# A change to a kernel

A Trainium2 kernel in raw Bass. Each change is traced through the code before it is run; then its result is given, and at the end why.

## The inputs

From the reference program:

~~~python
D_MODEL = 1024
BATCH = 1
SEQ = 1024
DEPTH = 1
DEC_BATCH = 8
DEC_SEQ = 8
PAST_LEN = 2048
PAGE_SIZE = 128
H_ATT = 8
DH_ATT = 64
H_IDX = 8
D_IDX = 64
TOPK_MAX = 256
Q_BLOCK = 128
LRU_W = 512
LRU_BLOCKS = 8
LRU_BS = LRU_W // LRU_BLOCKS
CONV_W = 4
LRU_C = 8.0
H_MEM = 4
DH_MEM = 128
N_MEM = 256
D_FF = 2816
N_BRANCH = 3
EPS = 1e-6
IN_SIZES = (H_ATT * DH_ATT, H_ATT * DH_ATT, H_ATT * DH_ATT, H_IDX * D_IDX, D_IDX, H_IDX,
            LRU_W, LRU_W, H_MEM * DH_MEM, N_BRANCH * D_MODEL)
D_IN = sum(IN_SIZES)
kernel_name = "hybrid_dsa_rglru_memxattn_macaron_step"
~~~

The reference program's inputs, by name, type and shape:

~~~text
x_prompt: float32 [1, 1024, 1024]
x_sample: float32 [8, 8, 1024]
cache_k: float32 [1, 160, 128, 8, 64]
cache_v: float32 [1, 160, 128, 8, 64]
cache_kidx: float32 [1, 160, 128, 64]
page_table: int32 [8, 16]
cache_mem_k: float32 [1, 8, 256, 4, 128]
cache_mem_v: float32 [1, 8, 256, 4, 128]
state_conv: float32 [1, 8, 3, 512]
state_h: float32 [1, 8, 512]
mem_prompt: float32 [1, 256, 1024]
norm_ffn1_g: float32 [1, 1024]
w_ffn1_in: float32 [1, 1024, 5632]
w_ffn1_out: float32 [1, 2816, 1024]
norm_mix_g: float32 [1, 1024]
w_in: float32 [1, 1024, 6728]
q_norm_g: float32 [1, 64]
k_norm_g: float32 [1, 64]
w_attn_o: float32 [1, 512, 1024]
conv_w: float32 [1, 4, 512]
conv_b: float32 [1, 512]
lru_wa: float32 [1, 8, 64, 64]
lru_ba: float32 [1, 512]
lru_wi: float32 [1, 8, 64, 64]
lru_bi: float32 [1, 512]
lru_lambda: float32 [1, 512]
w_lru_o: float32 [1, 512, 1024]
norm_mem_g: float32 [1, 1024]
w_mem_kv: float32 [1, 1024, 1024]
mem_q_norm_g: float32 [1, 128]
mem_k_norm_g: float32 [1, 128]
w_mem_o: float32 [1, 512, 1024]
w_out: float32 [1, 1024, 1024]
norm_ffn2_g: float32 [1, 1024]
w_ffn2_in: float32 [1, 1024, 5632]
w_ffn2_out: float32 [1, 2816, 1024]
~~~

## The kernel

This version passes the check below. Parts that the changes do not touch are left out, as marked.

~~~python
from contextlib import ExitStack, contextmanager
import numpy as np
import concourse.bass as bass
from concourse import mybir
F32 = mybir.dt.float32
F32R = mybir.dt.float32r
BF16 = mybir.dt.bfloat16
I32 = mybir.dt.int32
ALU = mybir.AluOpType
ACT = mybir.ActivationFunctionType
AX = mybir.AxisListType
P = 128
# ... lines 13 to 18 left out
KT = D // P
# ... lines 20 to 30 left out
LRU_W = 512
LT = LRU_W // P
# ... lines 33 to 36 left out
CH = [(0, 364), (364, 362), (726, 362)]
# ... lines 38 to 47 left out
class Memory:
    def __init__(self, nc):
        self.nc = nc
        self.n = 0
# ... lines 52 to 64 left out
AT_W = AT_H + 2 * KT * NT * 4
AT_C = AT_W + 9 * 4096
# ... lines 67 to 72 left out
        for sem, value in job["needs"]:
# ... lines 74 to 91 left out
OPS = 7
B11, T2, B21, T3, T1, T4, B22 = range(OPS)
T_PLACE = {T1: 1, T2: 2, T4: 3, T3: 4}
HI_ORDER = (B11, T1, B21, T2, B22, T4, T3)
LO_ORDER = (B11, T1, T2, B21, T3, T4, B22)
PLAIN_ORDER = (B11, T2, B21, T3, T1, T4, B22)
class Operands:
# ... lines 99 to 104 left out
    def __init__(self, sem, mem, bank, bank_t, x, gain, ones, ident, tag, first_bank, small, hi_order=HI_ORDER, lo_order=LO_ORDER):
        self.bank, self.bank_t, self.x, self.gain, self.ones, self.ident = bank, bank_t, x, gain, ones, ident
        self.first_bank = first_bank
        self.hi_order, self.lo_order = (hi_order, HI_ORDER), (lo_order, LO_ORDER)
        self.f, self.r = [], []
        for s, (t0, w) in enumerate(HV):
            self.f.append(mem.at(f"op_f{s}{tag}", [P, 2 * OPS, 4, w], F32, AT_H + self.BASE[s]))
            self.r.append(mem.at(f"op_r{s}{tag}", [P, 2 * OPS, 4, w], F32R, AT_H + self.BASE[s]))
        self.diag = mem.at(f"op_diag{tag}", [P, 5, P], F32, AT_A + 60416)
        self.rs = mem.at(f"op_rs{tag}", [P, 2, 288], F32, AT_A + 15872)
        self.root = mem.at(f"op_root{tag}", [P, 9], F32, small)
        self.eps = mem.at(f"op_eps{tag}", [P, 1], F32, small + 64)
        self.rooted, self.inverted, self.eps_set = sem(f"op_rooted{tag}"), sem(f"op_inverted{tag}"), sem(f"op_eps_set{tag}")
        self.diag_made, self.spread, self.rs_copied = sem(f"op_diag_made{tag}"), sem(f"op_spread{tag}"), sem(f"op_rs_copied{tag}")
        self.scaled, self.mixed, self.high = sem(f"op_scaled{tag}"), sem(f"op_mixed{tag}"), sem(f"op_high{tag}")
        self.low = sem(f"op_low{tag}")
# ... lines 121 to 143 left out
    def dve_diag(self, dve, s, tiles=None):
# ... lines 145 to 148 left out
        for t in tiles or range(first, last):
            w = TT[t][1]
            dve.tensor_scalar(self.diag[0:w, t - first, 0:w], self.ident[0:w, 0:w], self.root[0:w, t:t + 1], None,
# ... lines 152 to 170 left out
    def wait_free(self, eng, s, slot):
        if s and slot in self.FREED_BY:
            f = self.feed
            eng.wait_ge(f.multiplied, f.after(2 * f.G - 1, self.FREED_BY[slot]))
# ... lines 175 to 204 left out
    def low_part(self, eng, s, o):
        eng.wait_ge(self.high, OPS * s + self.hi_order[s].index(o) + 1)
# ... lines 207 to 216 left out
    def pe_wait(self, pe, s, o):
        pe.wait_ge(self.low, OPS * s + self.lo_order[s].index(o) + 1)
def products(pe, out, w_hi, w_lo, a_hi, a_lo, ks, start, stop, flip=False):
    n = len(ks)
    for i, (kw, ka) in enumerate(ks):
        for j, (w, a) in enumerate(((w_hi, a_hi), (w_hi, a_lo), (w_lo, a_hi))):
            left, right = (a(ka), w(kw)) if flip else (w(kw), a(ka))
# ... lines 224 to 229 stand in the diff
S_PLACE = {S1: 1, S2: 2, S3: 3, S4: 4}
BANK_OF = (0, 1, 0, 1, 3, 2, 3)
OPENS = (True, True, False, False, True, True, False)
FIRST = (0, 4, 1, 2, 3, 5, 6)
POSTS = 7
POST_OF = (1, 2, 3, 4, 4, 5, 6)
class Feed:
# ... lines 237 to 243 stand in the diff
        self.a_hi = mem.at(f"a_hi{tag}", [P, 2, 576], F32R, AT_A)
        self.a_lo = mem.at(f"a_lo{tag}", [P, 2, 576], F32R, AT_A + 4608)
        raw5 = mem.at(f"raw5{tag}", [P, 1024], F32, AT_A + 9216)
        self.sg = mem.at(f"sg{tag}", [P, 576], F32, AT_A + 18432)
        self.up = mem.at(f"up{tag}", [P, 576], F32, AT_A + 20736)
        more_hi = mem.at(f"more_hi{tag}", [P, 4, 512], F32R, AT_A + 23040)
        more_lo = mem.at(f"more_lo{tag}", [P, 4, 512], F32R, AT_A + 31232)
        raw3 = mem.at(f"raw3{tag}", [P, 2, 1024], F32, AT_A + 39424)
        self.sums = mem.at(f"sums{tag}", [P, 4, 512], F32, AT_A + 47872)
        self.s1 = mem.at(f"s1{tag}", [P, 288], F32, AT_A + 56064)
        self.u2 = mem.at(f"u2{tag}", [P, 288], F32, AT_A + 57216)
        self.u3 = mem.at(f"u3{tag}", [P, 288], F32, AT_A + 58368)
        self.raw = [raw[:, i, :] for i in range(3)] + [raw3[:, i, :] for i in range(2)] + [raw5[:, :]]
        self.ring_hi = [w_hi[:, i // 2, i % 2 * 512:(i % 2 + 1) * 512] for i in range(6)] + [more_hi[:, i, :]
                                                                                           for i in range(4)]
        self.ring_lo = [w_lo[:, i // 2, i % 2 * 512:(i % 2 + 1) * 512] for i in range(6)] + [more_lo[:, i, :]
                                                                                           for i in range(4)]
        self.loaded = [sem(f"unit_loaded{i}{tag}") for i in range(6)]
        self.high, self.low, self.combined = sem(f"piece_high{tag}"), sem(f"piece_low{tag}"), sem(f"combined{tag}")
        self.low_out, self.low_last = sem(f"out_low{tag}"), sem(f"last_low{tag}")
        self.multiplied, self.out_ready = sem(f"multiplied{tag}"), sem(f"out_ready{tag}")
        self.first_copied, self.posted, self.silu_done = sem(f"first_copied{tag}"), sem(f"posted{tag}"), sem(f"silu{tag}")
        self.prod_done, self.prod_high, self.prod_low = sem(f"prod{tag}"), sem(f"prod_high{tag}"), sem(f"prod_low{tag}")
        self.x_added = sem(f"x_added{tag}")
        self.win = w_in.rearrange("(k p) n -> p k n", p=P)
        self.wout = w_out.rearrange("(r p) n -> p r n", p=P)
        self.few_pairs = {self.ROUNDS - 1: (2, 4, 6)}
    def order(self, g):
        return self.start if g == 0 else FIRST if g == 2 * self.G else range(OPS)
    def after(self, g, n):
        return OPS * g + self.order(g).index(n) + 1
    def half(self, i):
        return i // self.G
    def piece(self, g, m):
        return PIECES * (g // 2) + OPS * (g % 2) + m
    def pairs(self, i):
        return self.few_pairs.get(i, (0, 2, 4, 6))
    def half_added(self, s):
        return KT * self.G * (s + 1)
# ... lines 283 to 289 left out
    def on_sp(self, sp, between):
        for i in range(self.ROUNDS):
            for u in range(6):
# ... lines 293 to 295 left out
                j = i % self.G
                if u < 4:
                    col = (u % 2) * D_FF + (2 * j + u // 2) * P
                    sp.dma_start(self.raw[u].rearrange("p (k n) -> p k n", k=KT),
                                 self.win[:, :, col:col + P]).then_inc(self.loaded[u], 16)
                else:
                    sp.dma_start(self.raw[u].rearrange("p (a n) -> p a n", a=1),
                                 self.wout[:, 2 * j + u - 4:2 * j + u - 3, :]).then_inc(self.loaded[u], 16)
    def source(self, p):
        i, n = divmod(p, PIECES)
        if n >= 14:
            q, r = divmod(n - 14, 2)
            return self.raw[4 + r][:, q * 512:(q + 1) * 512]
        t, m = divmod(n, OPS)
        if m in S_HOME:
            return self.sums[:, S_HOME[m], :]
        unit = self.raw[2 * t + (m == A22)]
        return unit[:, 0:512] if m == A11 else unit[:, 512:1024]
    def high_part(self, act, p):
        i, n = divmod(p, PIECES)
        if i >= self.ROUNDS:
            return
        t, m = divmod(n, OPS)
# ... lines 319 to 324 left out
        if p >= self.RING:
            i0, n0 = divmod(p - self.RING, PIECES)
            if n0 < 14:
                act.wait_ge(self.multiplied, self.after(2 * i0 + n0 // OPS, n0 % OPS))
            else:
                act.wait_ge(self.out_ready, KT * i0 + (4 if n0 < 16 else 8))
        act.copy(self.ring_hi[(p + self.turned) % self.RING], self.source(p)).then_inc(self.high, 1)
    def low_part(self, pool, p):
        pool.wait_ge(self.high, p + 1)
        pool.tensor_tensor(self.ring_lo[(p + self.turned) % self.RING], self.source(p), self.ring_hi[(p + self.turned) % self.RING].bitcast(F32),
                           ALU.subtract).then_inc(self.low, 1)
    def out_low_part(self, dve, i, n):
        p = PIECES * i + 2 * OPS + n
        dve.wait_ge(self.high, p + 1)
        dve.tensor_tensor(self.ring_lo[(p + self.turned) % self.RING], self.source(p), self.ring_hi[(p + self.turned) % self.RING].bitcast(F32),
                          ALU.subtract).then_inc(self.low_out, 1)
    def last_low_part(self, dve, i, t):
        p = PIECES * i + OPS * t + A22
        if i < self.ROUNDS:
            dve.wait_ge(self.high, p + 1)
            dve.tensor_tensor(self.ring_lo[(p + self.turned) % self.RING], self.source(p),
                              self.ring_hi[(p + self.turned) % self.RING].bitcast(F32),
                              ALU.subtract).then_inc(self.low_last, 1)
    def wait_low(self, eng, p):
        i, n = divmod(p, PIECES)
        if n in (A22, OPS + A22):
            eng.wait_ge(self.low_last, 2 * i + n // OPS + 1)
        elif n < 2 * OPS:
            eng.wait_ge(self.low, 2 * (OPS - 1) * i + n - (n > A22) - (n > OPS + A22) + 1)
        else:
            eng.wait_ge(self.low_out, 4 * i + n - 2 * OPS + 1)
    def on_pool(self, pool, between):
        for p in range(PIECES * self.ROUNDS):
            between(pool, p)
            if p % PIECES < 2 * OPS and p % PIECES not in (A22, OPS + A22):
                self.low_part(pool, p)
    def combine(self, dve, g, m):
        if g >= 2 * self.ROUNDS:
            return
        i, t = divmod(g, 2)
        gate, up = self.raw[2 * t], self.raw[2 * t + 1]
# ... lines 366 to 374 left out
                           S4: (a12, s(S2), ALU.subtract)}[m]
        dve.tensor_tensor(s(m), left, right, op).then_inc(self.combined, 1)
    def product(self, pe, g, n):
        i, t = divmod(g, 2)
        s = self.half(i)
# ... lines 380 to 385 stand in the diff
        if i and OPENS[n]:
            pair = 4 * t + (0 if n < 2 else 2)
            pairs = self.pairs(i - 1)
            if pair in pairs:
                pe.wait_ge(self.x_added, KT * (i - 1) + max(j for j in range(KT) if pairs[j % len(pairs)] == pair) + 1)
# ... lines 391 to 396 left out
        hi, lo = self.ring_hi[(p + self.turned) % self.RING], self.ring_lo[(p + self.turned) % self.RING]
# ... lines 398 to 400 left out
    def down(self, pe, i, hooks, after=None):
        s = self.half(i)
        w = HV[s][1]
        pairs = self.pairs(i)
        group = len(pairs)
        def part(j, c, r, start, stop):
            p = PIECES * i + 14 + 2 * (j // 4) + r
            hi, lo = self.ring_hi[(p + self.turned) % self.RING], self.ring_lo[(p + self.turned) % self.RING]
            return products(pe, self.bank[pairs[j % group] + c][:, 0:w],
# ... lines 410 to 414 left out
        for j in range(group):
            t, late = divmod(pairs[j], 4)
# ... lines 417 to 428 left out
        for j in range(group, KT):
            if j == 4:
                self.wait_low(pe, PIECES * i + 17)
            pe.wait_ge(self.x_added, KT * i + j - group + 1)
# ... lines 433 to 438 left out
    def on_pe(self, pe, hooks, after_down):
        for i in range(self.ROUNDS):
            for t in range(2):
                for place, n in enumerate(self.order(2 * i + t)):
                    hooks(pe, i, t, place)
                    self.product(pe, 2 * i + t, n)
            self.down(pe, i, hooks, after_down if i == self.ROUNDS - 1 else None)
# ... lines 446 to 468 left out
    def on_act(self, act, hooks, first_highs):
        for i in range(self.ROUNDS):
            turn = i == self.G - 1
            for t in range(2):
                g = 2 * i + t
                at = self.piece(g, 0) + self.RING
                for n in range(OPS):
# ... lines 476 to 537 left out
    def add(self, dve, i, j):
        s = self.half(i)
        t0, w = HV[s]
        pairs = self.pairs(i)
# ... lines 542 to 544 left out
        if i % self.G:
            dve.wait_ge(self.x_added, KT * (i - 1) + j + 1)
        dve.scalar_tensor_tensor(to, self.bank_t[:, b:b + 2, 0:w], 0.5, to, ALU.mult, ALU.add).then_inc(self.x_added, 1)
    def on_dve(self, dve, hooks, before_adds, after_add):
        ops = self.ops
# ... lines 550 to 615 left out
        ops, g = self.ops, 2 * i + 2
# ... lines 617 to 639 left out
        ops, s = self.ops, self.half(g // 2)
# ... lines 641 to 649 left out
        ops = self.ops
# ... lines 651 to 666 left out
def decoder_step(nc, I, O):
    ctx = ExitStack()
    with ctx:
        mem = Memory(nc)
        bank_t = ctx.enter_context(nc.psum_tensor("bank", [P, 8, 512], F32))
        bank = [bank_t[:, b, :] for b in range(8)]
        h_hi = mem.at("h_hi", [P, KT, NT], F32R, AT_H)
        h_lo = mem.at("h_lo", [P, KT, NT], F32R, AT_H + KT * NT * 4)
        raw = mem.at("raw", [P, 3, 1024], F32, AT_W)
        w_hi = mem.at("w_hi", [P, 3, 1024], F32R, AT_W + 3 * 4096)
        w_lo = mem.at("w_lo", [P, 3, 1024], F32R, AT_W + 6 * 4096)
        x = mem.at("x", [P, KT, NT], F32, AT_X)
        ident = mem.at("ident", [P, P], F32, AT_C)
# ... lines 680 to 697 left out
        with phase(nc) as sem:
            ops1 = Operands(sem, mem, bank, bank_t, x, column("g_ffn1", 0, KT), ones, ident, "_ffn1", 7, AT_C + 3808)
            feed1 = Feed(sem, mem, bank, bank_t, ops1, x, raw, w_hi, w_lo, I["w_ffn1_in"][0], I["w_ffn1_out"][0],
                         "_ffn1")
            (set_sp, set_between, set_pool, set_boxes, set_pe_hooks, set_act, set_act_hooks, set_dve,
             set_dve_hooks, set_first_highs) = setup_and_feed(nc, sem, mem, bank, feed1, x, ident, ones, ones_half, ident16, par, misc, I)
# ... lines 704 to 707 left out
            mix_sp, mix_pool, mix_pe, mix_act, mix_dve, mix_next, last_values = mixing_inputs(
                nc, sem, mem, bank, feed1, norm_mix, x, x_kept, h_hi, h_lo, raw, w_hi, w_lo, ident, I, O, scratch,
# ... lines 710 to 720 left out
            with nc.Block() as block:
                @block.sync
                def _(sp):
# ... lines 724 to 727 left out
                def _(pool):
# ... lines 729 to 733 left out
                def _(pe):
# ... lines 735 to 737 left out
                def _(act):
# ... lines 739 to 742 left out
                def _(dve):
# ... lines 744 to 754 left out
        with phase(nc) as sem:
            kh_sp, kh_pool, kh_pe, kh_act, kh_dve, kh_after = keys_and_heads(
                nc, sem, mem, bank, bank_t, ident, column, raw, w_hi, w_lo, qT, kT, qmT, mkT, mv, rq, gains, I, O, scratch,
                mix_next, m_hi, m_lo, last_values)
# ... lines 759 to 765 stand in the diff
             att_blocks) = attention(
                nc, sem, mem, bank, bank_t, ident, ident16, qT, kT, qmT, mkT, mv, rq, gains, bias, bias_s, rep, I, O, mg_tail,
                kh_after)
            (res_sp, res_between, res_pe_hooks, res_after_down, res_pe, res_act_hooks, res_act, res_dve) = results(
                nc, sem, mem, bank, feed2, x, ident, O)
# ... lines 771 to 779 left out
            with nc.Block() as block:
                @block.sync
                def _(sp):
# ... lines 783 to 788 left out
                def _(pool):
# ... lines 790 to 793 left out
                def _(pe):
# ... lines 795 to 800 left out
                def _(act):
# ... lines 802 to 807 left out
                def _(dve):
# ... lines 809 to 814 left out
def setup_and_feed(nc, sem, mem, bank, feed, x, ident, ones, ones_half, ident16, par, misc, I):
    ops = feed.ops
# ... lines 817 to 832 left out
    turned = sem("turned")
    evicted, late_evicted = sem("evicted"), sem("late_evicted")
# ... lines 835 to 857 left out
    def turn(pe, n):
# ... lines 859 to 868 left out
        mm.then_inc(turned, 1)
    def evict(eng, copy, n):
        job = jobs[n]
        eng.wait_ge(turned, n + 1)
# ... lines 873 to 894 left out
    def on_pool(pool):
        pool.memset(ident[:, :], 0.0).then_inc(cleared, 1)
# ... lines 897 to 919 left out
    def pe_hooks(pe, i, t, place):
# ... lines 921 to 926 left out
        elif 1 <= i < SPREAD and (t, place) == (0, 2):
            pe.wait_ge(feed.x_added, KT * i)
# ... lines 929 to 932 left out
        elif (i, t, place) == (SPREAD, 0, 2):
            pe.wait_ge(feed.x_added, KT * SPREAD)
# ... lines 935 to 1002 left out
def results(nc, sem, mem, bank, feed, x, ident, O):
    early = mem.at("rows_early", [P, D], F32, AT_A + 13312)
    rows = mem.at("rows", [P, 5, D], F32, AT_H)
    turned, evicted = sem("y_turned"), [sem("y_evicted_act"), sem("y_evicted_dve")]
# ... lines 1007 to 1015 left out
    def turn(pe, b, t, half):
# ... lines 1017 to 1019 left out
        mm.then_inc(turned, 1)
    def pe_hooks(pe, i, t, place):
        if t == 0 and FROM <= i < FROM + N0:
            if place == 1:
                pe.wait_ge(feed.x_added, KT * (i - 1) + 6)
# ... lines 1025 to 1033 left out
        for before in range(m - 1, -1, -1):
# ... lines 1035 to 1038 left out
    def after_down(pe, j):
        last = KT * (feed.ROUNDS - 1)
        if j == 5:
            pe.wait_ge(feed.x_added, last + 4)
        for m in {5: (0, 1), 6: (2, 3), 7: (4,)}.get(j, ()):
            late_turn(pe, m)
    def on_pe(pe):
        pe.wait_ge(feed.x_added, KT * feed.ROUNDS)
        for m in range(5, 10):
            late_turn(pe, m)
    def act_hooks(act, i, t, n):
        if t == 0 and n == 2 and FROM <= i < FROM + N0:
# ... lines 1051 to 1053 left out
            act.wait_ge(turned, i - FROM + 1)
            act.copy(early[:, half * 512:(half + 1) * 512], bank[2][:, :]).then_inc(evicted[0], 1)
    def late_evict(eng, copy, m, me):
        t, half = LATE[m]
        w = TT[t][1]
        if by[m] == me:
            eng.wait_ge(turned, N0 + m + 1)
# ... lines 1061 to 1082 left out
class NormBehind:
    EARLY_AT = 12
    SUM_AT = 19
    def __init__(self, sem, mem, bank, feed, x, gain, ones, hi, lo, tag):
        self.bank, self.feed, self.x, self.gain, self.ones, self.hi, self.lo = bank, feed, x, gain, ones, hi, lo
        self.sq = mem.at(f"nsq{tag}", [P, 3, CW], F32, AT_A + 13312)
        self.ss = mem.at(f"nss{tag}", [P, NT], F32, AT_A + 60416)
        self.rs = self.ss
        self.hn = mem.at(f"nhn{tag}", [P, 4, CW], F32, AT_A + 47872)
        self.eps = mem.at(f"neps{tag}", [P, 1], F32, AT_C + 4000)
        self.squared, self.added, self.summed = sem(f"squared{tag}"), sem(f"added{tag}"), sem(f"summed{tag}")
        self.rooted, self.inverted, self.normed = sem(f"rooted{tag}"), sem(f"inverted{tag}"), sem(f"normed{tag}")
        self.high, self.eps_set = sem(f"high{tag}"), sem(f"eps_set{tag}")
        self.low = [sem(f"low_even{tag}"), sem(f"low_odd{tag}")]
# ... lines 1097 to 1103 left out
    def act_square(self, act, c, k):
        t0, w = CH[c]
        act.wait_ge(self.feed.x_added, self.final(c, k))
# ... lines 1107 to 1129 left out
    def pe_hooks(self, pe, i, t, place):
        if (i, t, place) == (self.SUM_AT, 0, 2):
            pe.wait_ge(self.feed.x_added, KT * i)
# ... lines 1133 to 1189 left out
    def dve_before_adds(self, dve):
        f = self.feed
        f.wait_low(dve, PIECES * (f.ROUNDS - 1) + 13)
# ... lines 1193 to 1204 left out
class Indexer:
    def __init__(self):
        self.order = [2, 3, 4, 5, 6, 7, "S"]
        window = {2: (15, 19), 3: (20, 27), 4: (29, 38), 5: (41, 53), 6: (55, 69), 7: (71, 87)}
        self.jobs = []
        self.slots = {}
        self.of_block = {}
        for i in self.order[:-1]:
            keys = (i + 1) * P
            mine = [(i, h, k0, min(512, keys - k0)) for h in range(H) for k0 in range(0, keys, 512)]
            a, b = window[i]
            self.of_block[i] = range(len(self.jobs), len(self.jobs) + len(mine))
            for n, job in enumerate(mine):
                self.slots.setdefault(a + n * (b - a) // len(mine), []).append(len(self.jobs))
                self.jobs.append(job)
        self.sample_first = 15
        self.sample_jobs = 4 * DEC_B
# ... lines 1222 to 1227 left out
def mixing_inputs(nc, sem, mem, bank, feed, norm, x, x_kept, h_hi, h_lo, raw, w_hi, w_lo, ident, I, O, scratch, bias, bias_s, rep, misc, column, m_hi, m_lo):
    w_in = I["w_in"][0].rearrange("(k p) n -> p k n", p=P)
# ... lines 1230 to 1238 left out
    N = len(units)
# ... lines 1240 to 1258 left out
    S = place("S", [P, 2, SEQ], F32, 2 * SEQ * 4)
# ... lines 1260 to 1301 left out
    evicted = sem("mix_evicted")
# ... lines 1303 to 1317 left out
    def dst_of(n):
        kind, j, _ = units[n]
# ... lines 1320 to 1343 left out
    conv_done, gates, gated, powers, rooted = (sem("conv_done"), sem("lru_gates"), sem("lru_gated"), sem("lru_powers"),
# ... lines 1345 to 1349 left out
    EARLY = 3
    GATES = {(36, 0): 0, (40, 1): 1, (44, 1): 2, (48, 1): 3}
# ... lines 1352 to 1358 left out
    order = [(n, c) for c in range(len(CH)) for n in range(EARLY)] + [(n, c) for n in range(EARLY, N)
                                                                      for c in range(len(CH))]
    KW_DONE = order.index((0, len(CH) - 1)) + 1
    def on_sp(sp):
# ... lines 1363 to 1375 left out
        for n in range(N + 2):
            if n < N:
# ... lines 1378 to 1381 left out
                sp.dma_start(raw[:, n % 3, :].rearrange("p (k c) -> p k c", k=KT),
                             w_in[:, :, units[n][2]:units[n][2] + P]).then_inc(loaded[n % 3], 16)
            if n == EARLY - 1:
                for c, (t0, w) in enumerate(CH):
                    sp.wait_ge(feed.x_added, norm.final(c, KT - 1))
# ... lines 1387 to 1415 left out
            if n - 3 in turn_of:
                kind, j, _ = units[n - 3]
# ... lines 1418 to 1431 left out
        sp.wait_ge(y_out, 16 * LT)
# ... lines 1433 to 1437 left out
    def on_pool(pool):
# ... lines 1439 to 1498 left out
        pool.tensor_tensor(w_lo[:, N % 3, :], key_raw(0), w_hi[:, N % 3, :].bitcast(F32),
                           ALU.subtract).then_inc(key_low, 1)
    def on_pe(pe):
        def sample_turn(job):
# ... lines 1503 to 1507 left out
            for g in range(2):
                mm = pe.transpose(bank[7][:, g * P:(g + 1) * P],
                                  kx[:, job % 8, 2 * g:2 * g + 2, :].rearrange("p g d -> p (g d)"), ident[:, :])
# ... lines 1511 to 1542 left out
        def prompt_dots(m):
# ... lines 1544 to 1548 left out
            if m == ix.of_block[i][0]:
                pe.wait_ge(qq_low, 2 * (ix.order.index(i) + 1))
# ... lines 1551 to 1553 left out
        def turn_v(n):
# ... lines 1555 to 1561 left out
            for g, (a, b) in enumerate(V_TILES):
                for t in range(a, b):
                    t0, w = TT[t]
                    mm = pe.transpose(bank[3 + g][0:w, (t - a) * P:(t - a + 1) * P], vt[:, j % 2, t0:t0 + w],
                                      ident[:, :])
                mm.then_inc(v_turned, 1)
        def turn_states():
            pe.wait_ge(state_in, 16)
            for j in range(LT):
                mm = pe.transpose(bank[7][:, j * 24:(j + 1) * 24], state[:, j * P:(j + 1) * P], ident[0:24, 0:24])
            mm.then_inc(state_turned, 1)
        def turn_tails():
            pe.wait_ge(scanned, LT)
            pe.wait_ge(m_low, KT)
            for j in range(LT):
                mm = pe.transpose(bank[6][0:36, j * P:(j + 1) * P], tail[:, j, :], ident[:, :])
            mm.then_inc(tail_turned, 1)
        def turn_memory(g):
            if g == 0:
                pe.wait_ge(m_scaled, 2)
                pe.wait_ge(gated, 6 * LT)
            elif g >= 2:
                pe.wait_ge(m_low, 2 * (g - 1))
            for k in range(2):
                for t in range(2):
                    at_ = (2 * g + k) * P
# ... lines 1588 to 1594 stand in the diff
            pe.wait_ge(conv_done, j + 1)
# ... lines 1596 to 1601 stand in the diff
                          stop=True).then_inc(gates, 1)
        for q, (n, c) in enumerate(order):
            kind, j, _ = units[n]
            t0, w = CH[c]
            if c == 0:
                pe.wait_ge(low, n + 1)
            hi = lambda k, n=n: w_hi[:, n % 3, k * P:(k + 1) * P]
# ... lines 1609 to 1622 stand in the diff
                pe.wait_ge(evicted, KW_DONE)
                for t, (a, rows) in enumerate(TT):
                    if t % 2 == 0 and t >= 4:
                        pe.wait_ge(kw_copied, t - 2)
                    pe.transpose(bank[3 + t % 4][0:rows, 0:P], kw[:, a:a + rows],
                                 ident[:, :]).then_inc(kw_turned, 1)
# ... lines 1629 to 1638 left out
                new_dots()
            if 0 <= s < ix.sample_jobs:
                sample_turn(s)
            for m in ix.slots.get(q, []):
                prompt_dots(m)
# ... lines 1644 to 1653 stand in the diff
                turn_memory(2)
                turn_memory(3)
# ... lines 1656 to 1661 stand in the diff
            if n < 3:
                act.wait_ge(*((feed.multiplied, 14 * feed.ROUNDS), (feed.out_ready, KT * (feed.ROUNDS - 1) + 4),
                              (feed.out_ready, KT * feed.ROUNDS))[n])
            else:
                act.wait_ge(ready, 3 * (n - 2) if n >= 6 else 7 + n - 3)
            act.copy(w_hi[:, n % 3, :], raw[:, n % 3, :]).then_inc(high, 1)
# ... lines 1668 to 1679 left out
        def evict(q):
            n, c = order[q]
            kind, j, _ = units[n]
# ... lines 1683 to 1734 left out
        def memory_square(t):
            act.wait_ge(mem_in[t], 16)
            act.wait_ge(x_used, LT)
# ... lines 1738 to 1773 left out
        for q, (n, c) in enumerate(order):
            kind, j, _ = units[n]
# ... lines 1776 to 1840 left out
            if (n, c) == KEY_HIGH:
                act.wait_ge(key_in[0], 16)
                act.wait_ge(ready, 3 * (N - 2))
                act.copy(w_hi[:, N % 3, :], key_raw(0)).then_inc(key_high, 1)
# ... lines 1845 to 1854 left out
    def on_dve(dve):
# ... lines 1856 to 1884 left out
        def stack_low(i):
            dve.wait_ge(qq_high, 2 * (ix.order.index(i) + 1))
# ... lines 1887 to 1923 left out
        def take_states():
            dve.wait_ge(state_turned, 1)
            dve.tensor_copy(states[:, :], bank[7][:, 0:LT * 24]).then_inc(states_copied, 1)
# ... lines 1927 to 1977 left out
        def memory_low(first):
            dve.wait_ge(driven, 2 * LT)
            dve.wait_ge(scanned, LT)
# ... lines 1981 to 1991 left out
        def add_head(i, m):
            _, h, k0, w = ix.jobs[m]
# ... lines 1994 to 2042 left out
def keys_and_heads(nc, sem, mem, bank, bank_t, ident, column, raw, w_hi, w_lo, qT, kT, qmT, mkT, mv, rq, gains, I, O, scratch, first_slot, m_hi, m_lo, last_values):
    tiles = [("k", j) for j in range(4)] + [("q", j) for j in range(4)] + [("qm", j) for j in range(4)]
    N, M = len(tiles), 8
    G, R = 4, 32
# ... lines 2047 to 2078 left out
    q_turned, rq_made, q_sent = sem("q_turned"), sem("rq_made"), sem("q_sent")
# ... lines 2080 to 2139 left out
    def on_pe(pe):
        def w(which, u):
            return lambda k: which[:, place_of(u), k * P:(k + 1) * P]
        def keys(u):
# ... lines 2144 to 2147 left out
            products(pe, bank[6 + u % 2][:, 0:N_MEM], w(w_hi, u), w(w_lo, u), lambda k: m_hi[:, k, :],
                     lambda k: m_lo[:, k, :], [(k, k) for k in range(KT)], True, True).then_inc(ready, 1)
        def values(p, t, part):
# ... lines 2151 to 2157 left out
            mm = products(pe, bank[6 + t][:, 0:2 * P].rearrange("p (a c) -> p a c", a=2), pair(w_hi), pair(w_lo),
# ... lines 2159 to 2162 left out
        def sums(n):
# ... lines 2164 to 2166 left out
            for c in range(G):
# ... lines 2168 to 2212 left out
        spread(2)
        values(0, 1, 0)
        sums(5)
        spread(3)
        values(0, 1, 1)
# ... lines 2218 to 2223 stand in the diff
        sums(9)
        sums(10)
        sums(11)
        values(1, 1, 0)
        values(1, 1, 1)
        pe.wait_ge(q_inverted, 1)
        pe.wait_ge(q_rooted, 1)
        for t in range(2):
            mm = pe.transpose(bank[1][:, t * P:(t + 1) * P], qs[:, t * P:(t + 1) * P], ident[:, :])
        mm.then_inc(q_turned, 1)
        pe.wait_ge(blocks_made, G)
# ... lines 2235 to 2239 left out
    def on_act(act, first_queries, first_keys):
        def high_part(u):
# ... lines 2242 to 2244 left out
            act.copy(w_hi[:, place_of(u), :], raw[:, slot(u), :]).then_inc(high, 1)
        def square(n):
# ... lines 2247 to 2250 left out
            if n < 4:
                act.activation(sq[n % 3][:, :, :], home[kind][:, j, :].rearrange("p (g n) -> p g n", g=G), ACT.Square
                               ).then_inc(squared, 1)
            else:
                act.activation(sq[n % 3][:, :, 0:QW], home[kind][:, j, 0:SEQ].rearrange("p (g n) -> p g n", g=G), ACT.Square
# ... lines 2256 to 2307 left out
    def on_dve(dve, first_lows, sample_blocks):
# ... lines 2309 to 2312 left out
        dve.tensor_reduce(rows[:, :], ident[:, :].rearrange("p (c r) -> p r c", c=G), AX.X, ALU.add).then_inc(rows_made, 1)
# ... lines 2314 to 2358 left out
        turned = bank[1][:, 0:2 * P].rearrange("p (t c r) -> p c t r", t=2, c=G)
        to = rq[:, :, :].rearrange("p (c t) r -> p c t r", c=G)
        dve.tensor_scalar(to[:, :, :, 0:H], turned[:, :, :, 0:H], -1.0, None, ALU.mult).then_inc(rq_made, 1)
        dve.tensor_copy(to[:, :, :, H:12], turned[:, :, :, H:12]).then_inc(rq_made, 1)
# ... lines 2363 to 2366 left out
    after = dict(keys_normed=(k_normed, 8), heads_summed=(summed, N), products_done=(ready, 8), mem_values=(copied, 8),
                 mem_keys_normed=(mk_normed, 1), mem_keys_stored=(mk_out, 16), mem_values_stored=(mv_out, 16),
                 roots_made=(rq_made, 2), even_rows_stored=(stored[0], 32), odd_rows_stored=(stored[1], 32))
# ... lines 2370 to 2430 left out
def attention(nc, sem, mem, bank, bank_t, ident, ident16, qT, kT, qmT, mkT, mv, rq, gains, bias, bias_s, rep, I, O, tail, heads):
# ... lines 2432 to 2469 left out
    bank_of, before = [], []
# ... lines 2471 to 2494 left out
    turned = sem("turned2")
    evicted = [sem("turn_act"), sem("turn_dve")]
# ... lines 2497 to 2502 left out
    for entry, _, _ in plan:
# ... lines 2504 to 2530 left out
    def evict(eng, copy, me, entry, turn):
# ... lines 2532 to 2534 left out
        eng.wait_ge(turned, turn + 1)
        kind = entry[0]
        if kind == "turn":
            _, d, g, w = entry
# ... lines 2539 to 2547 left out
        elif kind == "pt":
            _, b_, g = entry
# ... lines 2550 to 2659 left out
    def on_pe(pe):
        after_heads(pe, "mem_keys_normed")
        values_there = False
        for entry, turn, step in plan:
# ... lines 2664 to 2666 left out
            if turn is not None:
                if before[turn] is not None:
# ... lines 2669 to 2675 left out
            tb = bank[bank_of[turn]] if turn is not None else None
# ... lines 2677 to 2703 left out
            elif kind == "turn":
                _, d, g, w = entry
                pe.wait_ge(exped, 2 * d + (1 if g + w <= blocks_of(d) // 2 else 2))
                for q in range(w):
                    mm = pe.transpose(tb[:, q * P:(q + 1) * P], pb[d % 2][:, (g + q) * P:(g + q + 1) * P], ident[:, :])
                mm.then_inc(turned, 1)
# ... lines 2710 to 2731 left out
            elif kind == "inverse":
                d = s
                pe.wait_ge(spread, d + 1)
                for e in range(1 if doubles[d][0] == "att" else 2):
                    mm = pe.transpose(tb[:, e * P:(e + 1) * P], inv[:, e, :], ident[:, :])
                mm.then_inc(turned, 1)
            elif kind == "sc":
                _, b, g = entry
# ... lines 2740 to 2746 stand in the diff
                    pe.wait_ge(k_in[m % KG], 16 * GP * (m // KG + 1))
                for j in range(4):
                    a = b * NS + 16 * j
                    pe.matmul(bank[5][32 * j:32 * j + 32, 0:w], rep[:, a:a + 32],
                              bias_s[:, g * 512:g * 512 + w], start=True, stop=False, tile_position=(0, 32 * j))
# ... lines 2752 to 2768 left out
            elif kind == "pt":
                pe.wait_ge(s_exp, s + 1)
                g = entry[2]
                if g < 4:
                    for q in range(4):
                        k = 4 * g + q
                        mm = pe.transpose(tb[:, q * P:(q + 1) * P], ps[:, k * P:(k + 1) * P], ident[:, :])
                else:
                    mm = pe.transpose(tb[0:DEC_T, 0:P], ps[:, PAST:PAST + DEC_T], ident[:, :])
                mm.then_inc(turned, 1)
# ... lines 2779 to 2795 left out
            elif kind == "ot":
                pe.wait_ge(s_norm, s + 1)
                pe.transpose(tb[:, 0:P], os_[:, :], ident[:, :]).then_inc(turned, 1)
            elif kind == "mpt":
                pe.wait_ge(m_exp, s + 1)
                for j in range(2):
                    mm = pe.transpose(tb[:, j * P:(j + 1) * P], pm[:, j * P:(j + 1) * P], ident[:, :])
                mm.then_inc(turned, 1)
# ... lines 2804 to 2813 left out
            elif kind == "mot":
                pe.wait_ge(m_norm, s + 1)
                pe.transpose(tb[:, 0:P], om_[:, :], ident[:, :]).then_inc(turned, 1)
# ... lines 2817 to 2827 left out
    def on_act(act):
        for entry, turn, _ in plan:
# ... lines 2830 to 2837 left out
            if kind == "exp":
# ... lines 2839 to 2841 left out
                for e in range(2):
# ... lines 2843 to 2848 left out
                    if d >= 2 and e == 0:
                        act.wait_ge(turned, turns_of(d - 2)[-1] + 1)
                    act.activation(p_, scores_of(d, e), ACT.Exp, bias=nm[:, c:c + 1], scale=root(d, e),
                                   accum_out=rsum[:, c:c + 1]).then_inc(exped, 1)
            elif kind == "sc":
                _, b, g = entry
                w = 512 if g < 4 else DEC_T
                act.wait_ge(used5, use_of[entry] + 1)
                if b >= 1:
                    act.wait_ge(turned, turn_of[("pt", b - 1, 4)] + 1)
# ... lines 2859 to 2864 left out
            elif kind == "msc":
                act.wait_ge(m_max, s + 1)
                if s >= 1:
                    act.wait_ge(turned, turn_of[("mpt", s - 1)] + 1)
# ... lines 2869 to 2880 left out
    def on_dve(dve):
        after_heads(dve, "roots_made")
        for entry, turn, _ in plan:
# ... lines 2884 to 2892 left out
            if kind == "scores":
# ... lines 2894 to 2902 left out
                if what == "att":
                    if d >= 2:
                        dve.wait_ge(turned, turns_of(d - 2)[-1] + 1)
# ... lines 2906 to 2913 left out
            elif kind == "invert":
# ... lines 2915 to 2917 left out
                if d >= 1:
                    dve.wait_ge(turned, turn_of[("inverse", d - 1)] + 1)
# ... lines 2920 to 2942 left out
            elif kind == "pv":
# ... lines 2944 to 2947 left out
                if s >= 1:
                    dve.wait_ge(turned, turn_of[("ot", s - 1)] + 1)
# ... lines 2950 to 2952 left out
            elif kind == "mpv":
# ... lines 2954 to 2957 left out
                if s >= 1:
                    dve.wait_ge(turned, turn_of[("mot", s - 1)] + 1)
# ... lines 2960 to 2963 left out
    tail.bind(dict(
# ... lines 2965 to 2969 left out
        first_evicted=(evicted[held[1] % 2], held[1] // 2 + 1),
        third_evicted=(evicted[held[3] % 2], held[3] // 2 + 1),
        turned=(turned, n_turns), act_evicted=(evicted[0], (n_turns + 1) // 2), dve_evicted=(evicted[1], n_turns // 2)))
    return on_sp, on_pe, on_act, on_dve, prefetch, first_values, clear_blocks, first_queries, first_keys, first_lows, sample_blocks
EARLY_PRODUCTS = 2
def merge(nc, sem, mem, bank, feed, x, raw, w_hi, w_lo, qT, qmT, x_kept, I, scratch):
# ... lines 2976 to 2987 left out
    sq = [mem.at(f"mg_sq{c}", [P, w], F32, AT_A + at) for c, ((_, w), at) in enumerate(zip(WIDE, (62976, 65024, 66176)))]
    branches = [("w_lru_o", oy), ("w_attn_o", qT), ("w_mem_o", qmT)]
    gate_of = [1, 0, 2]
    order = [1, 3, 5, 0, 2, 4]
    of_attention = {}
    def after_attention(eng, name):
        eng.wait_ge(*of_attention[name])
# ... lines 2995 to 3001 left out
    w_out = I["w_out"][0].rearrange("(k p) n -> p k n", p=P)
    N1, N2 = 12, 2 * KT
    N = N1 + N2
# ... lines 3005 to 3007 left out
    ops = feed.ops
    squared, added_squares, summed = sem("mg_squared"), sem("mg_added_squares"), sem("mg_summed")
    SPREAD = 6
    ss = [mem.at(f"mg_ss{s}", [P, 2 * w], F32, AT_A + at) for s, ((_, w), at) in enumerate(zip(HV, (56064, 44032)))]
# ... lines 3012 to 3014 left out
    def on_sp(sp):
# ... lines 3016 to 3023 left out
        after_attention(sp, "keys_scored")
        after_attention(sp, "pages_used")
        sp.dma_start(oy[:, :, :], scratch["y"].rearrange("j p n -> p j n")).then_inc(y_in, 16)
        gates(0)
        after_attention(sp, "values_used")
        for n in range(N):
            if n >= 3:
                sp.wait_ge(low, n - 2)
            if n >= N1:
                u = n - N1
                late, j = divmod(u, KT)
                sp.dma_start(raw[:, n % 3, :].rearrange("p (k c) -> p k c", k=KT),
                             w_out[:, :, j * P:(j + 1) * P]).then_inc(loaded[n % 3], 16)
# ... lines 3037 to 3046 left out
            sp.dma_start(raw[:, n % 3, :].rearrange("p (k c) -> p k c", k=4),
# ... lines 3048 to 3058 left out
    def on_pool(pool):
        for n in range(N):
            pool.wait_ge(high, n + 1)
            pool.tensor_tensor(w_lo[:, n % 3, :], raw[:, n % 3, :], w_hi[:, n % 3, :].bitcast(F32),
                               ALU.subtract).then_inc(low, 1)
        for m_ in (S1, S2, S3, S4):
            feed.combine(pool, 0, m_)
    def branch_product(pe, q):
# ... lines 3067 to 3076 stand in the diff
            after_attention(pe, ("values_freed", "exped", "exped", "act_evicted")[q - 2])
        if q >= 6:
            pe.wait_ge(taken, q - 5)
        for k in range(4):
            if u == 0 and half == 0 and c == 0:
                pe.wait_ge(o_low, 4 * br + k + 1)
            mm = products(pe, bank[order[q % 6]][:, 0:w],
                          lambda k: w_hi[:, n % 3, k * 256 + half * P:k * 256 + half * P + P],
                          lambda k: w_lo[:, n % 3, k * 256 + half * P:k * 256 + half * P + P],
# ... lines 3086 to 3088 left out
    def on_pe(pe):
        for q in range(EARLY_PRODUCTS, ITEMS):
            branch_product(pe, q)
        for i, (j, c) in enumerate(outs):
            n = N1 + unit_of[i]
            q = ITEMS + i
            t0, w = WIDE[c]
            if c < 2:
                pe.wait_ge(low, n + 1)
            if i < 6:
                pe.wait_ge(taken, q - 5)
# ... lines 3100 to 3105 stand in the diff
                              lambda k: w_lo[:, n % 3, k * P:(k + 1) * P], lambda k: m_hi[:, k, t0:t0 + w],
                              lambda k: m_lo[:, k, t0:t0 + w], [(k, k)], k == 0, k == KT - 1)
            mm.then_inc(ready, 1)
            if i == KT + 2:
                sum_squares(pe, 0, KT)
# ... lines 3111 to 3121 left out
    def high_part(act, n):
# ... lines 3123 to 3125 left out
        act.copy(w_hi[:, n % 3, :], raw[:, n % 3, :]).then_inc(high, 1)
# ... lines 3127 to 3135 left out
    def on_act(act):
        def split(br):
            if br == 1:
                after_attention(act, "normed")
                after_attention(act, "dve_evicted")
# ... lines 3141 to 3196 left out
    def pe_hooks(pe, i, t, place):
# ... lines 3198 to 3202 left out
        elif (i, t, place) == (SPREAD, 0, 2):
            pe.wait_ge(feed.x_added, KT * SPREAD)
# ... lines 3205 to 3337 left out
def kernel(**inputs):
# ... lines 3339 to 3346 left out
    I = {name: nc.dram_tensor(f"in_{name}", a.shape, mybir.dt.from_np(a.dtype), kind="ExternalInput").ap()
# ... lines 3348 to 3356 left out
    return tuple(out[name] for name in RESULTS)
~~~

## The check

Each version is built for the chip and then run in the instruction-level simulator with its race detector on. The run must end, and the outputs must be finite and agree with the reference within bounds. A version can fail by a data race, a semaphore race, a deadlock, NaN or inf, wrong values, a read of memory that it has not written, or a refusal by the build. The simulator fills memory that was never written with NaN and refuses most reads of bytes that still belong to an earlier tile.

## Change 1, to the kernel above

~~~diff
--- before.py
+++ after.py
@@ -224,6 +224,9 @@
             mm = pe.matmul(out, left, right, start=(start and i == 0 and j == 0),
                            stop=(stop and i == n - 1 and j == 2))
     return mm
+def hold(pe, out, ident, n):
+    for _ in range(n):
+        pe.matmul(out[:, 0:P], ident[:, :], ident[:, :], start=True, stop=True)
 PIECES = 18
 A11, S2, A12, S3, S1, A22, S4 = range(OPS)
 S_HOME = {S1: 0, S2: 1, S3: 2, S4: 3}
@@ -237,7 +240,8 @@
     G = D_FF // (2 * P)
     ROUNDS = 2 * G
     RING = 10
-    def __init__(self, sem, mem, bank, bank_t, ops, x, raw, w_hi, w_lo, w_in, w_out, tag, start=FIRST, turned=0):
+    def __init__(self, sem, mem, bank, bank_t, ops, x, raw, w_hi, w_lo, w_in, w_out, tag, start=FIRST, turned=0, start_bank=None):
+        self.start_bank = start_bank
         self.bank, self.bank_t, self.ops, self.x = bank, bank_t, ops, x
         self.start, self.turned = start, turned
         ops.feed = self
@@ -380,6 +384,12 @@
         w = HV[s][1]
         p = self.piece(g, n)
         out = self.bank[4 * t + BANK_OF[n]][:, 0:w]
+        if g == 2 * self.G + 1 and n == 2:
+            pairs = self.pairs(i - 1)
+            pe.wait_ge(self.x_added, KT * (i - 1) + max(j for j in range(KT) if pairs[j % len(pairs)] == 6) + 1)
+            hold(pe, self.bank[6], self.ops.ident, 8)
+        if self.start_bank is not None and g == 0 and n in self.start[:2]:
+            hold(pe, self.bank[self.start_bank], self.ops.ident, 8)
         self.wait_low(pe, p)
         if g % (2 * self.G) == 0:
             self.ops.pe_wait(pe, s, n)
@@ -759,7 +769,7 @@
             ops2 = Operands(sem, mem, bank, bank_t, x, column("g_ffn2", 0, KT), ones, ident, "_ffn2", 6, AT_C + 3904,
                             PLAIN_ORDER, PLAIN_ORDER)
             feed2 = Feed(sem, mem, bank, bank_t, ops2, x, raw, w_hi, w_lo, I["w_ffn2_in"][0], I["w_ffn2_out"][0],
-                         "_ffn2", tuple(range(OPS)), 2)
+                         "_ffn2", tuple(range(OPS)), 2, 7)
             (mg_sp, mg_between, mg_pool, mg_pe, mg_pe_hooks, mg_act, mg_act_hooks, mg_dve, mg_dve_hooks, mg_first_highs, mg_tail) = merge(
                 nc, sem, mem, bank, feed2, x, raw, w_hi, w_lo, qT, qmT, x_kept, I, scratch)
             (att_sp, att_pe, att_act, att_dve, att_prefetch, att_first_values, att_clear, att_queries, att_keys, att_lows,
@@ -1588,7 +1598,7 @@
                     mm = pe.transpose(bank[6 + g % 2][:, (2 * k + t) * P:(2 * k + t + 1) * P],
                                       m_in(t)[:, at_:at_ + P], ident[:, :])
             mm.then_inc(m_turned, 1)
-        def lru_gates(j):
+        def lru_gates(j, q):
             if j == 0:
                 pe.wait_ge(w_in_sem, 64)
                 pe.wait_ge(states_copied, 1)
@@ -1596,6 +1606,9 @@
             for m in range(6):
                 g, c = divmod(m, 3)
                 t0, w = CH[c]
+                if (j, m) == (LT - 1, 2):
+                    pe.wait_ge(evicted, q - 1)
+                    hold(pe, bank[(q + 1) % 3], ident, 20)
                 if 6 * j + m >= 2:
                     pe.wait_ge(gated, 6 * j + m - 1)
                 pe.matmul(bank[6 + m % 2][:, 0:w], wab[:, g, j, :], conv[:, t0:t0 + w], start=True,
@@ -1609,14 +1622,21 @@
             lo = lambda k, n=n: w_lo[:, n % 3, k * P:(k + 1) * P]
             if q == 2:
                 pe.wait_ge(feed.x_added, KT * (feed.ROUNDS - 1) + 7)
+            if q == 5:
+                pe.wait_ge(feed.x_added, KT * feed.ROUNDS)
+                hold(pe, bank[5], ident, 14)
             if q >= 3:
                 pe.wait_ge(evicted, q - 2)
             for k in range(KT):
+                if q == 0 and k == 5:
+                    hold(pe, bank[1], ident, 8)
                 if n == 0:
                     pe.wait_ge(norm.low[k % 2], 4 * c + k // 2 + 1)
                 mm = products(pe, bank[q % 3][:, 0:w], hi, lo, lambda k: h_hi[:, k, t0:t0 + w],
                               lambda k: h_lo[:, k, t0:t0 + w], [(k, k)], k == 0, k == KT - 1)
             mm.then_inc(ready, 1)
+            if q == 0:
+                hold(pe, bank[1], ident, 10)
             if q in (0, 3):
                 norm.pe_sum(pe, 1 if q == 0 else 2)
             if n == EARLY and c == 0:
@@ -1644,10 +1664,12 @@
             if (n, c) == (32, 0):
                 turn_states()
             if (n, c) in GATES:
-                lru_gates(GATES[n, c])
+                lru_gates(GATES[n, c], q)
             if c == 0 and n >= 1 and units[n - 1][0] == "v":
                 turn_v(n - 1)
             if (n, c) == MEM_FIRST:
+                pe.wait_ge(evicted, q - 1)
+                hold(pe, bank[(q + 1) % 3], ident, 34)
                 turn_memory(0)
                 turn_memory(1)
             if (n, c) == MEM_SECOND:
@@ -1656,6 +1678,7 @@
             if (n, c) == TAILS:
                 turn_tails()
         turn_v(N - 1)
+        hold(pe, bank[0], ident, 12)
     def on_act(act):
         def high_part(n):
             act.wait_ge(loaded[n % 3], 16 * (n // 3 + 1))
@@ -2218,6 +2241,7 @@
         sums(6)
         sums(7)
         memory_spread()
+        hold(pe, bank[0], ident, 12)
         values(1, 0, 0)
         sums(8)
         values(1, 0, 1)
@@ -2740,7 +2764,10 @@
                 if use_of[entry]:
                     pe.wait_ge(freed5, use_of[entry])
                 if b == 0 and g == 0:
+                    hold(pe, bank[1], ident, 14)
                     pe.wait_ge(built, 12)
+                if b == 0 and g == 3:
+                    hold(pe, bank[5], ident, 10)
                 w = 512 if g < 4 else DEC_T
                 if g < GROUPS:
                     m = GROUPS * b + g
@@ -3067,10 +3094,12 @@
         n, half, c = q // 6, q // 3 % 2, q % 3
         br, u = divmod(n, 4)
         t0, w = CH[c]
+        if q in (0, 1):
+            after_attention(pe, ("first_evicted", "third_evicted")[q])
+        if q == 0:
+            hold(pe, bank[order[0]], ops.ident, 36)
         if half == 0 and c == 0:
             pe.wait_ge(low, n + 1)
-        if q in (0, 1):
-            after_attention(pe, ("first_evicted", "third_evicted")[q])
         if q == 5:
             after_attention(pe, "dve_evicted")
         if q in (2, 3, 4, 5):
@@ -3100,6 +3129,8 @@
             else:
                 pe.wait_ge(done, i - 5)
             for k in range(KT):
+                if i == 0 and k == KT - 1:
+                    hold(pe, bank[7], ops.ident, 10)
                 if j == 0:
                     pe.wait_ge(m_low, 3 * k + (2, 3, 3)[c])
                 mm = products(pe, bank[order[q % 6]][:, 0:w], lambda k: w_hi[:, n % 3, k * P:(k + 1) * P],
~~~

### Trace

1. The hunks in order.
 - `hold`: n fp32 matmuls of `ident` by `ident` into `out[:, 0:P]`, each start and stop.
 - `Feed.__init__`: new `start_bank`, default None.
 - `Feed.product`: at g = 2G+1, n = 2, an `x_added` wait and 8 holds in bank 6; for `start_bank`, 8 holds at g = 0 in the first two products.
 - `feed2`: passes 7 as `start_bank`.
 - `lru_gates(j, q)`: an `evicted` wait and 20 holds in bank (q+1)%3 at j = 3, m = 2.
 - `mixing_inputs` loop: holds in bank 5 at q = 5 and in bank 1 inside and after q = 0.
 - `MEM_FIRST`: an `evicted` wait and 34 holds in bank (q+1)%3; after the last `turn_v`, 12 in bank 0.
 - `keys_and_heads`: 12 holds in bank 0 after `memory_spread()`.
 - `attention`: 14 in bank 1 before `built`, 10 in bank 5 at b = 0, g = 3.
 - `merge`: two `after_attention` waits moved up, 36 holds in bank `order[0]`; 10 in bank 7 at i = 0, k = KT-1.

2. Is the new instruction legal? `ident` is F32 [128,128] in SBUF, and `out[:, 0:P]` is 128 fp32 columns, 512 bytes of a 2 KiB bank. The Trainium skill's PSUM page has TensorE write fp32 into one bank per matmul. The same `ident` tile already feeds PE transposes. Feed 1 leaves `start_bank` at None, so its first products add no early read of `ident`; its new use comes at round 11, long after the setup transposes. Legal.

3. Does a hold destroy an accumulation? `first_mm` clears bits over the whole bank in the written quadrants, as the PSUM page states, so only the hold's own bank matters. At q = 0, k = 5 the open group is in bank 0 and the hold is in bank 1. At `merge` i = 0 the product bank is `order[q % 6]`, one of 0 to 5, against bank 7. Neither open group is touched.

4. Feed, round G. D_FF = 2816 gives G = 11, so g = 23, i = 11, t = 1. For n = 2 the output bank is 4 + 0 = 4, while n = 0, 1 opened banks 4 and 5. Bank 6 is first opened by n = 5 of this item. Who read it last? Round 10 uses pairs (0,2,4,6), and pair 6 covers banks 6 and 7 at j = 3 and 7. The new wait gives max j = 7, hence `x_added` >= 8*10 + 8 = 88, every add of round 10. Those adds read `bank_t[:, b:b + 2, ...]`, so bank 6 is drained. Can the wait hang? The n = 4 product of the same item already waits for pair 6, value 88. Only n = 2 and 3 lie between. The DVE order in lines 550 to 615 is left out, but an add's shown inputs are the earlier round's outputs.

5. Could the second-half operand spread of `feed2` in bank 6 still be read there? `first_bank` is 6 for ops2. At g = 22 `self.ops.pe_wait(pe, s, n)` requires low parts of half 1, which come from values scaled by the spread. Those finished before g = 23. Closed by that wait.

6. `start_bank` 7 at g = 0, n = 0 and 1. The hold is before `wait_low` and `pe_wait`. Earlier users of bank 7 in `merge` are its hold and perhaps the square sums. PE order covers these PE writes; a reader of a sum in bank 7 would need a wait. The sum's bank and its waits lie in the left-out lines 3111 to 3121. Nothing printed shows a live reader; this remains open.

7. Mixing, q = 0. The last feed round has pairs (2,4,6), so banks 0 and 1 carry no down product. Bank 1's t = 0 products must be consumed before `down` can use the resulting activation. The next writer of bank 1 is q = 1, after both holds, and starts its group afresh.

8. Mixing, q = 5. Last-round pairs by j are 2,4,6,2,4,6,2,4, so bank 5 is last read at j = 7. The new `feed.x_added` wait for KT*ROUNDS covers j = 7. `norm.pe_sum(pe, 2)` ran after q = 3; its bank is in left-out lines, so no conflict can be shown.

9. `evicted` in the gate and memory holds. A product q waits `evicted >= q - 2`, meaning items 0..q-3, and reuses bank q%3. Bank (q+1)%3 was last used by q-2, which needs `evicted >= q - 1`: exactly the new wait. For q = 100, bank 2 was item 98's and 99 evictions cover 0..98. Product q+1 needs the same count, so the wait only moves earlier. For the gates it follows m = 0 and 1, and `gated` needs at most 19 at m = 2. The ACT loop's placement of gate work is left out; item q-2 precedes the product after which these gates are issued.

10. The tail hold in bank 0. `order` has 3N items; item 3N-3 is in bank 0, and product 3N-1 waits only for items up to 3N-4. Could item 3N-3 be unread? `turn_v(N - 1)` transposes `vt[:, j % 2, t0:t0 + w]` over all tiles, which must be filled by evicting all three chunks of unit N-1. Its wait is in left-out lines 1555 to 1561, but correct transposes require that eviction. Bank 0 is then free.

11. `keys_and_heads`, bank 0. The printed products use banks 6 and 7 and the query turn uses bank 1. The banks of `sums` and `memory_spread` are in left-out lines 2164 to 2212. No printed reader of bank 0 is live at the hold.

12. `attention`. The g = 3 hold in bank 5 stands after `pe.wait_ge(freed5, use_of[entry])`, and the following score matmuls open bank 5 again with start=True. The bank 1 hold is weaker: it precedes `built`, and bank 1 was read by DVE through `turned` for `rq`. The place of `("sc", 0, 0)` in `plan` and the waits before it are left out, so the printed lines do not decide it.

13. `merge`. `order[0]` is 1, and the hold comes after `first_evicted`, the wait that formerly guarded product q = 0's own write into bank 1. Moving this before `low` merely changes two waits' order on PE. At q = 1, c = 1, so no `low` wait exists. The attention evictions do not read this product. Bank 7 at i = 0 follows all branch products, which consume normalized attention results; the reader waits there are partly unseen.

14. Weighing. No certain fault follows. The riskiest new accesses are bank 1 in `attention` and bank 7 at feed 2's start, whose earlier readers are partly hidden; an unordered DVE or ACT read there would be the first failure. The access most clearly closed is bank (q+1)%3 by `pe.wait_ge(evicted, q - 1)`. The holds' results are never read, and the shown reuse begins with start=True. The forecast is a pass, with a bank race as the main alternative.

Verdict before the run: it passes the check (chance of passing: 69 in 100).

### Result

The version failed with a data race.

~~~text
PsumBankConflict: PSUM bank conflict (core 0): PE WRITE(bank) and the earlier DVE READ(bank) both use PSUM bank 1, partitions 0-31, and nothing orders them: the earlier instruction is DVE instruction #1851 and engine PE is only synchronized with DVE instructions through #1849.
Prior Instruction I-40693 : DVE TensorCopy out=[dt.float32@rq_100_22537_set+8:[[96, 128], [12, 8], [1, 4]]] in=[dt.float32@bank_set+520:[[4096, 128], [32, 4], [128, 2], [1, 4]]]  update:S[rq_made]++1
Current Instruction I-26160 :  PE Matmult out=[dt.float32@bank_set+512:[[4096, 128], [1, 128]]] in=[dt.float32@ident_7_55_set:[[128, 128], [1, 128]], dt.float32@ident_7_55_set:[[128, 128], [1, 128]]] start_tensor_calc=True stop_tensor_calc=True tile_size=(128, 128) tile_position=(0, 0) 
~~~

## Trying a fix

Step 12 suspected this: PE's `hold(pe, bank[1], ident, 14)`, I-26160, overwrites bank 1 unordered against I-40693, DVE #1851, the second `rq_made` copy; PE knows DVE only through #1849. The repair needs `rq_made` at 2, named `roots_made`, before the hold; it stays ahead of `built`.

~~~diff
--- before.py
+++ after.py
@@ -2765,4 +2765,5 @@
                     pe.wait_ge(freed5, use_of[entry])
                 if b == 0 and g == 0:
+                    after_heads(pe, "roots_made")
                     hold(pe, bank[1], ident, 14)
                     pe.wait_ge(built, 12)
~~~

Both DVE reads of `turned` increment `rq_made`, so a wait for 2 orders them before the hold. DVE needs `q_turned` first, which PE posts in the preceding phase part, so a deadlock is unlikely. No count or space changes. Later holds, in bank 7 for `merge` and `feed2` and bank 6 in round 11 of `feed2`, have not been reached and rest partly on left-out waits; a second bank race there is the main risk. Chance of passing: 80 in 100.

The patched version passed the check.

The patched version passes, so the run confirms that a PE wait for `roots_made` before the 14 holds closes the reported pair; it was not run on a chip. The patch cures the fault: the count 2 covers both reads. It gives up the overlap of these holds with those reads and keeps the rest of the change. That DVE needs `q_turned` first rests on a left-out wait, and that `after_heads` waits for the pair stored under the name rests on its left-out body. The check found no other place that needs mending.

## Why change 1 failed

The rule comes from the message and from the PSUM page of the Trainium skill: a PE write and a DVE read of one bank and quadrant must be ordered. Before the change, the printed code had no PE write of bank 1 at this place; the score matmuls go to bank 5. A chip could be harmed (not run): on overlap that page gives `PSUM_COLLISION` and wrong read data, and an early hold would overwrite transposed `qs` values.

The trace in hindsight. Step 12 named the right place and reader, "bank 1 was read by DVE through `turned` for `rq`", and rightly ended with "the printed lines do not decide it", since waits before the hold are left out. Step 14 went wrong: it ranked this access among the riskiest and forecast a pass all the same. A pass needed some earlier PE wait to cover both reads, and none was quoted.

The printed waits gave that no support. PE's opening wait in `attention` is `"mem_keys_normed"`, while `"roots_made"` was shown on DVE alone, and the hold was put ahead of `built`, the next wait shown. PE's own `q_inverted` and `q_rooted` waits precede the transposes, so they cannot cover a later read.

Step 14 also kept bank 7 at feed 2's start as a possible race. The patched version leaves that access unchanged and meets no conflict in the simulator. The arithmetic in steps 4, 8 and 9 recounts correctly: 88, j = 7, and 19.

To carry over. When dummy matmuls are added, find the earlier DVE and ACT accesses, reads and writes alike, of the chosen PSUM bank in the quadrants written. Check that each is ordered before the dummy, directly or through other waits. Where one is not, put a PE wait before the dummy for the count which that access posts.
